# A change to a kernel

A Trainium2 kernel in Tile. Each change is traced through the code before it is run; then its result is given, and at the end why.

## The inputs

From the reference program:

~~~python
D_MODEL = 1024
BATCH = 1
SEQ = 1024
DEPTH = 2
HEAD_DIM = 64
N_HEADS_A = 8
N_HEADS_B = 8
N_KV_HEADS_B = 2
DILATED_BRANCHES = ((128, 1), (512, 4), (2048, 16))
WINDOW_B = 128
REL_BUCKETS = 32
REL_MAX_DIST = 1024
N_REL_HEADS = N_HEADS_A + N_HEADS_B
D_ATTN_IN = (3 * N_HEADS_A + N_HEADS_B + 2 * N_KV_HEADS_B) * HEAD_DIM
D_ATTN_OUT = (N_HEADS_A + N_HEADS_B) * HEAD_DIM
RWKV_HEAD = 64
RWKV_HEADS = D_MODEL // RWKV_HEAD
DECAY_LORA = 64
AAA_LORA = 64
GATE_LORA = 128
D_FF = 4 * D_MODEL
N_ATTN_LAYERS = (DEPTH + 1) // 2
N_RWKV_LAYERS = DEPTH // 2
NORM_EPS = 1e-6
GN_EPS = 64e-5
NEG_INF = -1e30
kernel_name = 'hybrid_dilated_swa_rwkv7_encoder'
F32 = jnp.float32
_drawn_inputs = setup_inputs
def setup_inputs(seed: int = 0) -> dict:
    key = jax.random.key(seed)
    ks = iter(jax.random.split(key, 40))
    def nrm(shape, scale):
        return scale * jax.random.normal(next(ks), shape, F32)
    NA, NR, D = N_ATTN_LAYERS, N_RWKV_LAYERS, D_MODEL
    return {
        'x': nrm((BATCH, SEQ, D), 1.0),
        'rel_table': nrm((REL_BUCKETS, N_REL_HEADS), 0.5),
        'norm_g': 1.0 + nrm((DEPTH, 4, D), 0.05),
        'attn_w_in': nrm((NA, D, D_ATTN_IN), D ** -0.5),
        'attn_sink': nrm((NA, N_HEADS_B), 0.5),
        'attn_w_out': nrm((NA, D_ATTN_OUT, D), D_ATTN_OUT ** -0.5),
        'rk_mu_prev': jax.random.uniform(next(ks), (NR, 6, D), F32, 0.0, 0.5),
        'rk_mu_next': jax.random.uniform(next(ks), (NR, 6, D), F32, 0.0, 0.5),
        'rk_w_r': nrm((NR, D, D), D ** -0.5),
        'rk_w_k': nrm((NR, D, D), D ** -0.5),
        'rk_w_v': nrm((NR, D, D), D ** -0.5),
        'rk_w_o': nrm((NR, D, D), D ** -0.5),
        'rk_k_k': 0.85 + nrm((NR, D), 0.05),
        'rk_k_a': 1.0 + nrm((NR, D), 0.05),
        'rk_r_k': nrm((NR, RWKV_HEADS, RWKV_HEAD), 0.1),
        'rk_gn_w': 1.0 + nrm((NR, D), 0.05),
        'rk_gn_b': nrm((NR, D), 0.02),
        'rk_w0': -2.0 + nrm((NR, 2, D), 1.0),
        'rk_w1': nrm((NR, 2, D, DECAY_LORA), D ** -0.5),
        'rk_w2': nrm((NR, 2, DECAY_LORA, D), 0.1 * DECAY_LORA ** -0.5),
        'rk_a0': nrm((NR, 2, D), 0.5),
        'rk_a1': nrm((NR, 2, D, AAA_LORA), D ** -0.5),
        'rk_a2': nrm((NR, 2, AAA_LORA, D), 0.5 * AAA_LORA ** -0.5),
        'rk_g1': nrm((NR, 2, D, GATE_LORA), D ** -0.5),
        'rk_g2': nrm((NR, 2, GATE_LORA, D), GATE_LORA ** -0.5),
        'mlp_w1': nrm((DEPTH, D, D_FF), D ** -0.5),
        'mlp_w2': nrm((DEPTH, D_FF, D), D_FF ** -0.5),
    }
def setup_inputs(seed=0):
    import zlib
    import numpy as np
    out = dict(_drawn_inputs(seed))
    spreads = {}
    factors = {'attn_sink': 8.0, 'rk_gn_b': 5.948, 'rk_w1': 5.927, 'rk_w2': 6.125}
    for name, (base, spread) in spreads.items():
        noise = np.random.default_rng([zlib.crc32(name.encode()), seed]).standard_normal(out[name].shape)
        drawn = base * np.exp(spread * noise) if base else spread * noise
        out[name] = __import__('jax').numpy.asarray(drawn.astype(out[name].dtype))
    for name, factor in factors.items():
        out[name] = (out[name] * factor).astype(out[name].dtype)
    return out
~~~

## The kernel

This version passes the check below. Parts that the changes do not touch are left out, as marked.

~~~python
import numpy as np
from contextlib import ExitStack
import concourse.bass as bass
import concourse.tile as tile
from concourse import mybir
F32 = mybir.dt.float32
F32R = mybir.dt.float32r
AF = mybir.ActivationFunctionType
ALU = mybir.AluOpType
AX = mybir.AxisListType
PSUM = bass.MemoryType.PSUM
DRAM = bass.MemoryType.DRAM
P = 128
T = 1024
D = 1024
FF = 4096
KT = D // P
# ... lines 18 to 20 left out
def fsl(i, n):
    return slice(i * n, (i + 1) * n)
class Ctx:
    pass
def setup_consts(tc, ctx, ap):
    nc = tc.nc
    g = Ctx()
    cp = ctx.enter_context(tc.tile_pool(name="consts", bufs=1))
# ... lines 29 to 42 left out
def norm_feed(tc, g, es, grow, put, bank=None):
    nc = tc.nc
    sp = es.enter_context(tc.tile_pool(name="nf", bufs=2, side="right"))
    if bank is None:
        pp = es.enter_context(tc.tile_pool(name="nfp", bufs=2, space=PSUM, side="right"))
        bank = lambda: pp.tile([P, 512], F32, tag="pt", name="pt")
    grow_t = sp.tile([P, D], F32, name="ngrow", bufs=1)
    nc.gpsimd.dma_start(out=grow_t, in_=grow.partition_broadcast(P))
    def feed(tt, h):
        un = sp.tile([P, D], F32, tag="un", name="un")
        ss = sp.tile([P, 1], F32, tag="ss", name="ss")
        nc.scalar.activation(un, h, AF.Square, scale=1.0 / 32, accum_out=ss)
        r = rstd_of(nc, g, sp, ss, "rs")
        nc.vector.scalar_tensor_tensor(out=un, in0=h, scalar=r, in1=grow_t, op0=ALU.mult, op1=ALU.mult)
# ... lines 57 to 62 left out
def split_u(tc, es, es_f, g, grow):
# ... lines 64 to 67 left out
    def put(tt, kts, ps):
        o = (slice(None), kts, fsl(tt, P))
        nc.scalar.activation(uhi[o], ps, AF.Copy)
# ... lines 71 to 76 left out
def split_w(nc, raw, hi, lo):
    nc.scalar.activation(hi, raw, AF.Copy)
# ... lines 79 to 86 left out
def factor(nc, term, blocks, x_tile, hi, lo, add, sub):
# ... lines 88 to 92 left out
    nc.scalar.activation(hi, x, AF.Copy)
    sub.tensor_tensor(out=lo, in0=x, in1=hi, op=ALU.subtract)
def mlp_u(tc, g, es_t, es_u, es_f, grow):
# ... lines 96 to 101 left out
    def put(tt, kts, ps):
        nc.scalar.activation(u[:, kts, fsl(tt, P)], ps, AF.Copy)
        if tt < 4 and kts.start == 0:
            hi, lo = (t[:, :, fsl(tt, P)] for t in r.t[2])
            nc.scalar.activation(hi, ps, AF.Copy)
# ... lines 107 to 126 left out
def mlp(tc, g, es_t, es_u, mu, mj, h_dram, w1, w2, grow, tail):
# ... lines 128 to 130 left out
    with ExitStack() as es:
        dp = es.enter_context(tc.tile_pool(name="m_hd", bufs=1, space=DRAM))
# ... lines 133 to 135 left out
        ps = [es.enter_context(tc.tile_pool(name=f"m_ps{i}", bufs=n, space=PSUM, side=s))
              for i, (n, s) in enumerate(((6, "left"), (2, "right")))]
# ... lines 138 to 167 left out
        hs, ch = {}, {}
        def run1(p, m, w):
            c = ch.setdefault(p, {})
# ... lines 171 to 175 left out
            if m in (2, 5):
                c[m] = p1.tile([P, 512], F32, tag=f"q{m}", name="q", bufs=2)
                nc.scalar.activation(c[m], bank, AF.Copy)
# ... lines 179 to 251 left out
        def take(m):
            for i, sign in Seven.TO[m]:
                for j in range(4):
                    a = acc[i][:, j]
                    if i not in begun:
                        nc.scalar.activation(a, banks[j], AF.Copy)
# ... lines 258 to 281 left out
        for s in range(cuts[-1], NP):
# ... lines 283 to 294 left out
            for h in range(2):
                for f in range(2):
                    for x, (hi, lo), e in ((w2s, t[1], pool), (hp, t[0], dve)):
                        x, hi, lo = x[s][:, f, fsl(h, 512)], hi[f][h], lo[f][h]
                        nc.scalar.activation(hi, x, AF.Copy)
# ... lines 300 to 302 left out
        rs = [p2t(n) for n in room[:2]]
        bk = {}
        def product(tt):
            bk[tt] = [pm() for _ in range(2)]
            n, o = tt // 4, fsl(tt % 4, P)
            for i, (a, b) in enumerate(fac):
                for f in range(2):
                    for h in range(2):
                        mm3(nc, bk[tt][h], a[0][f][n][:, o], a[1][f][n][:, o], b[0][f][h], b[1][f][h],
                            i + f == 0, i == len(fac) - 1 and f == 1)
        st = {}
        def sums(tt):
            if tt + 1 < TT:
                product(tt + 1)
            if tt >= 2:
                rs.append(p2t(room[tt % 4]))
            hr, sq = (rs[tt][:, i] for i in range(2))
# ... lines 320 to 322 left out
            for h in range(2):
                dve.tensor_tensor(out=y[h], in0=y[h], in1=bk[tt][h], op=ALU.add)
# ... lines 325 to 327 left out
        def residual(tt):
            hr, sq, y, r = st[tt]
            for h in range(2):
                o = fsl(h, 512)
                dve.scalar_tensor_tensor(out=sq[:, o], in0=y[h], scalar=r, in1=grow_t[:, o], op0=ALU.mult, op1=ALU.mult)
# ... lines 333 to 347 left out
def bias_tables(tc, es, ap, bd_a, bd_b):
    nc = tc.nc
    sp = es.enter_context(tc.tile_pool(name="bt", bufs=1))
    pp = es.enter_context(tc.tile_pool(name="btp", bufs=2, space=PSUM))
    dp = es.enter_context(tc.tile_pool(name="btd", bufs=1, space=DRAM))
    row = dp.tile([16, NA + WB], F32, name="bd_r")
    tab = sp.tile([33, 16], F32, name="tab")
# ... lines 355 to 357 left out
    oh = sp.tile([33, n], F32, name="oh")
    nc.sync.dma_start(out=oh, in_=ap["c_onehot"])
    st = sp.tile([16, n], F32, name="st")
    for c0 in range(0, n, 512):
        cn = min(512, n - c0)
        ps = pp.tile([P, 512], F32, tag="ps", name="ps")
# ... lines 364 to 366 left out
    for h in range(8):
        nc.sync.dma_start(out=bd_a[h], in_=row[h:h + 1, :NA].to_broadcast([P, NA]))
    for h in range(8):
        nc.sync.dma_start(out=bd_b[h], in_=row[8 + h:9 + h, NA:].to_broadcast([P, WB]))
def skew(bd, h, off, pitch, rows, cols):
    base = bd[h]
    return bass.AP(base.tensor, base.offset + off + rows - 1, [[pitch - 1, rows], [1, cols]])
def attention(tc, g, ap, ocd):
    nc = tc.nc
    with ExitStack() as es:
        dp = es.enter_context(tc.tile_pool(name="a_d", bufs=1, space=DRAM))
# ... lines 378 to 385 left out
        with ExitStack() as e2:
            pv = e2.enter_context(tc.tile_pool(name="a_v", bufs=1))
            pv2 = e2.enter_context(tc.tile_pool(name="a_v2", bufs=2))
# ... lines 389 to 396 left out
            for tt in range(TT):
                xt = pv2.tile([P, D], F32, tag="xt", name="xt", bufs=3)
                nc.sync.dma_start(out=xt, in_=ap["x"][fsl(tt, P), :])
                feed(tt, xt)
                vn = pv2.tile([P, VROW], F32, tag="vn", name="vn")
                for c0, cn in ((0, 384), (384, 256)):
                    ps = pp.tile([P, 512], F32, tag="ps", name="ps")
# ... lines 404 to 410 left out
        cp = es.enter_context(tc.tile_pool(name="a_c", bufs=2))
        qp = es.enter_context(tc.tile_pool(name="a_q", bufs=2))
        vp = es.enter_context(tc.tile_pool(name="a_vt", bufs=1))
        bp = es.enter_context(tc.tile_pool(name="a_b", bufs=2))
        sp = es.enter_context(tc.tile_pool(name="a_s", bufs=5))
# ... lines 416 to 430 left out
        def make_q(widx):
            qs = [qp.tile([P, T], F32R, tag=f"q{j}", name=f"q{j}") for j in range(2)]
            for half, ps in project(widx):
                for j in range(2):
                    a, b = fsl(j, HD), fsl(1 - j, HD)
                    o = qs[j][:, fsl(half, 512)]
                    nc.scalar.activation(o[a], ps[a], AF.Copy, scale=-0.125)
                    nc.vector.scalar_tensor_tensor(out=o[b], in0=ps[a], scalar=-0.125, in1=o[a],
                                                   op0=ALU.mult, op1=ALU.subtract)
            return qs
        def make_k(widx):
            ks = [qp.tile([P, T], F32R, tag=f"k{j}", name=f"k{j}") for j in range(2)]
            kl = [qp.tile([P, T], F32R, tag=f"kl{j}", name=f"kl{j}") for j in range(2)]
            for half, ps in project(widx):
                hs = fsl(half, 512)
                for j in range(2):
                    a, b = fsl(j, HD), fsl(1 - j, HD)
                    nc.scalar.activation(ks[j][a, hs], ps[a], AF.Copy)
                    nc.vector.tensor_tensor(out=kl[j][a, hs], in0=ps[a], in1=ks[j][a, hs], op=ALU.subtract)
                    nc.scalar.activation(ks[j][b, hs], ps[a], AF.Copy)
# ... lines 451 to 454 left out
        def banded(tiles, q, k, bias, vtile, vcols, mneg, sink=None, W=256):
            po = None
            for i, (qsl, ksl, blocks, boff) in enumerate(tiles):
# ... lines 458 to 463 left out
                s = sp.tile([P, W], F32, tag="S", name="S")
                nc.vector.tensor_tensor_reduce(out=s[:, :n], in0=ps[:, :n], in1=bias[:, boff:boff + n], scale=1.0,
                                               scalar=BIGNEG, op0=ALU.add, op1=ALU.min, accum_out=mneg[:, i:i + 1])
                if sink is not None:
# ... lines 468 to 471 left out
                st = sp.tile([P, W], F32, tag="ST", name="ST")
                for b in range(nb):
                    nc.tensor.transpose(pt[:, fsl(b, P)], s[:, fsl(b, P)], g.ident)
                nc.scalar.activation(st[:, :n], pt[:, :n], AF.Copy)
# ... lines 476 to 482 left out
        def normalise(po, j, n, out, dall):
# ... lines 484 to 487 left out
            nc.vector.tensor_tensor(out=out, in0=po[:, :n, o0:o0 + HD],
                                    in1=rec[:, :n].unsqueeze(2).to_broadcast([P, n, HD]), op=ALU.mult)
# ... lines 490 to 496 left out
        for pr in range(4):
# ... lines 498 to 514 left out
            qs = make_q(pr)
            ks = make_k(4 + pr)
            o1, o2, o3 = (op.tile([P, TT, 130], F32, tag=f"o{i}", name=f"o{i}") for i in (1, 2, 3))
            for j in range(2):
                h = 2 * pr + j
                q, k = qs[j], ks[j]
# ... lines 521 to 555 left out
            for w, o in zip(ws, os_):
                nc.vector.tensor_tensor(out=w, in0=w, in1=sm, op=ALU.mult)
            for i in range(3):
                e = nc.vector if i == 0 else nc.gpsimd
                for j in range(2):
                    e.tensor_tensor(out=os_[i][:, :, j], in0=os_[i][:, :, j],
                                    in1=ws[i][:, :, j].unsqueeze(2).to_broadcast([P, TT, HD]), op=ALU.mult)
# ... lines 563 to 573 left out
        nc.vector.tensor_scalar(out=nsk, in0=sk, scalar1=-1.0, scalar2=None, op0=ALU.mult)
# ... lines 575 to 579 left out
        for pr in range(4):
            qs = make_q(8 + pr)
# ... lines 582 to 584 left out
            for j in range(2):
# ... lines 586 to 591 left out
                for i0, po in banded(tb, qs[j], kb[kv], bb, vb, vcols, mneg, nsk[:, h:h + 1], 384):
# ... lines 593 to 597 left out
                    nc.vector.tensor_tensor(out=oc[:, sl, fsl(j, HD)], in0=po[:, :, o0:o0 + HD],
                                            in1=dall[:, sl].unsqueeze(2).to_broadcast([P, 4, HD]), op=ALU.mult)
            nc.sync.dma_start(out=ocd[4 + pr], in_=oc)
def mix_out(tc, g, layer, o_tile, w_dram, h_in, natural, sink):
    nc = tc.nc
    with ExitStack() as es:
# ... lines 604 to 619 left out
        def split(tt, hf):
# ... lines 621 to 627 left out
            nc.scalar.activation(oh[:, ks], src, AF.Copy)
# ... lines 629 to 649 left out
        for tt in range(TT):
# ... lines 651 to 663 left out
            if tt < lead:
                y, junk = junk, [ins[tt][0][:, fsl(i, 4)] for i in range(2)]
                for i in range(2):
                    nc.scalar.activation(y[i], banks[tt][i], AF.Copy)
# ... lines 668 to 671 left out
            for i in range(2):
                o = fsl(i, 512)
                nc.vector.scalar_tensor_tensor(out=sq[:, o], in0=y[i], scalar=r, in1=grow_t[:, o], op0=ALU.mult,
                                               op1=ALU.mult)
                nc.vector.tensor_tensor(out=hr[:, o], in0=hr[:, o], in1=sq[:, o], op=ALU.add)
            sink(tt, hr)
RC = 64
HC = 8
HT = RC * HC
XP = 2 * (65 + 2 * RC)
# ... lines 682 to 684 left out
def rwkv_u(tc, g, es, ap):
# ... lines 686 to 695 left out
    nc.gpsimd.tensor_scalar(out=r.c0, in0=r.c0, scalar1=-1.0, scalar2=1.0, op0=ALU.mult, op1=ALU.add)
    def put(tt, kts, ps):
        nc.scalar.activation(u[:, kts, 1 + tt * P:1 + tt * P + P], ps, AF.Copy)
    r.put = put
    return r
def rwkv_proj(tc, g, ap, ru, dr):
    nc = tc.nc
    with ExitStack() as es:
        u, mu, c0 = ru.u, ru.mu, ru.c0
        def pool(name, bufs, side="right", st=es, space=None):
            kw = {"space": space} if space else {"side": side}
            return st.enter_context(tc.tile_pool(name=name, bufs=bufs, reuse_waits="tile", **kw))
# ... lines 708 to 721 left out
        nc.gpsimd.tensor_scalar(out=oka, in0=par[:, KA_], scalar1=-1.0, scalar2=1.0, op0=ALU.mult, op1=ALU.add)
# ... lines 723 to 727 left out
        def e64(x):
            return x.rearrange("p (e c t) -> p e c t", c=2, t=RC)
        def mix(c, kt, half, p, tag, bufs):
            at = lambda k: u[:, kt, half * 512 + k:half * 512 + 512 + k]
            x = psd.get("x", p0).tile([P, 512], F32, tag="x", name="x")
            nc.scalar.activation(x, at(1), AF.Copy, scale=c0[:, c, kt:kt + 1])
            for i in range(2):
                nc.vector.scalar_tensor_tensor(out=x, in0=at(2 * i), scalar=mu[:, i, c, kt:kt + 1], in1=x,
                                               op0=ALU.mult, op1=ALU.add)
            xh = p.tile([P, 512], F32R, tag=tag + "h", name=tag + "h", bufs=bufs)
            xl = p.tile([P, 512], F32R, tag=tag + "l", name=tag + "l", bufs=bufs)
            nc.scalar.activation(xh, x, AF.Copy)
            nc.vector.tensor_tensor(out=xl, in0=x, in1=xh, op=ALU.subtract)
            return xh, xl
        def stream(x_of, w, cols, tags, done):
            n = (cols.stop - cols.start) // P
            banks = [psd.get(t, pp).tile([P, 512], F32, tag=t, name="mm") for t in tags]
            for kt in range(KT):
# ... lines 746 to 750 left out
                nc.scalar.activation(whi, wr, AF.Copy)
# ... lines 752 to 759 left out
        def together(*streams):
            while next(streams[0], streams) is not streams:
# ... lines 762 to 773 left out
        def quad(x, pr, half):
            return x[pr // 2][:, pr % 2, ..., fsl(half, 512)] if len(x[0].shape) == 3 else x[pr // 2][:, pr % 2, :, fsl(half, 512)]
        def r_done(half):
            def done(pr, ps):
                o = po.tile([P, 512], F32, tag="o", name="o")
                nc.scalar.activation(o, ps, AF.Copy)
                nc.sync.dma_start(out=quad(dr.rk, pr, half)[:, 0], in_=o)
            return done
        ks, kks = {}, {}
        def k_done(half):
            def done(pr, ps):
                ks[pr, half] = pa.tile([P, 512], F32, tag="k", name="k", bufs=8)
                nc.scalar.activation(ks[pr, half], ps, AF.Copy)
            return done
        def v_done(half):
            def done(pr, ps):
                y = po.tile([P, 512], F32, tag="y", name="y")
                nc.sync.dma_start(out=y, in_=quad(yb, pr, half))
                o = po.tile([P, 512], F32, tag="o", name="o")
                nc.scalar.activation(o, ps, AF.Copy)
                nc.sync.dma_start(out=quad(dr.v, pr, half), in_=o)
                nc.gpsimd.tensor_tensor(out=y, in0=y, in1=o, op=ALU.mult)
                nc.sync.dma_start(out=quad(dr.y, pr, half), in_=y)
            return done
        def hidden(c, i, half):
            tgt = (tw, ta)[i]
            hs = fsl(half, 512)
            def done(_, ps):
                th = ph.tile([P, 512], F32, tag="th", name="th")
                nc.scalar.activation(th, ps, AF.Tanh if i == 0 else AF.Copy)
# ... lines 804 to 829 left out
        class Side:
# ... lines 831 to 840 left out
            def step(self):
                self.run = [x for x in self.run if next(x, 0) is None]
                for x in (self.new.pop(0) if self.new else ()):
                    if next(x, 0) is None:
                        self.run.append(x)
                return bool(self.new or self.run)
            def norm(self, nh, pr):
# ... lines 848 to 852 left out
                rs = pa.tile([P, 4, 2], F32, tag="rs", name="rs")
                flat = rs.rearrange("p c h -> p (c h)")
                nc.vector.tensor_scalar(out=flat, in0=ps[:, 0:8], scalar1=1e-24, scalar2=None, op0=ALU.max)
                nc.gpsimd.tensor_tensor(out=flat, in0=flat, in1=g.mhalf.to_broadcast([P, 8]), op=ALU.pow)
                yield
                ps = sm()
                for c in range(4):
                    for h in range(2):
                        nc.tensor.matmul(ps[fsl(h, 64), fsl(c, P)], lhsT=rs[:, c, h:h + 1].to_broadcast([P, 64]), rhs=g.ident,
                                         start=True, stop=True)
                nc.vector.scalar_tensor_tensor(out=kk, in0=ks[pr, nh], scalar=par[:, KK_, pr:pr + 1], in1=ps,
                                               op0=ALU.mult, op1=ALU.mult)
                nc.sync.dma_start(out=quad(dr.rk, pr, nh)[:, 1], in_=kk)
            def unit(self, w, nh, pr, d):
# ... lines 867 to 871 left out
                if d == 0:
# ... lines 873 to 875 left out
                    nc.sync.dma_start(out=w.r, in_=quad(dr.rk, pr, nh)[:, 0])
                flat = pa.tile([P, HC * 65], F32, tag="cs", name="cs", bufs=2)
                cs = flat.rearrange("p (e c t) -> p e c t", e=4, c=2)
                xo = pa.tile([P, 4, 2, 2, RC], F32, tag="xo", name="xo", bufs=2)
# ... lines 880 to 887 left out
                nc.vector.tensor_tensor_scan(out=flat, data0=m65, data1=flat, initial=0.0, op0=ALU.mult, op1=ALU.add)
                nc.vector.scalar_tensor_tensor(out=an, in0=a, scalar=-1.0, in1=rev(e64(kk)), op0=ALU.mult, op1=ALU.mult)
                nc.vector.tensor_scalar(out=a, in0=a, scalar1=par[:, KA_, pr:pr + 1], scalar2=oka[:, pr:pr + 1],
                                        op0=ALU.mult, op1=ALU.add)
                nc.gpsimd.tensor_tensor(out=a, in0=a, in1=rev(e64(k)), op=ALU.mult)
# ... lines 893 to 900 left out
                nc.scalar.activation(o, ps, AF.Copy)
                nc.sync.dma_start(out=quad(dr.g[d], pr, nh), in_=o)
                yield
                kr = pa.tile([P, 512], F32, tag="kr", name="kr", bufs=2)
                nc.vector.scalar_tensor_tensor(out=e64(kr), in0=rev(a), scalar=par[:, RK_, pr:pr + 1], in1=e64(w.r),
                                               op0=ALU.mult, op1=ALU.mult)
                ps = sm("s1")
                sd.last = nc.tensor.matmul(ps, lhsT=blk, rhs=kr, start=True, stop=True).ins
                yield
                if d == 0:
                    w.y = pa.tile([P, 512], F32, tag="y", name="y")
                nc.vector.tensor_tensor(out=w.y if d == 0 else kr, in0=ps, in1=o, op=ALU.mult)
                if d == 1:
                    nc.gpsimd.tensor_tensor(out=w.y, in0=w.y, in1=kr, op=ALU.add)
                    nc.sync.dma_start(out=quad(yb, pr, nh), in_=w.y)
        yb = dr.yb
        with ExitStack() as es_h:
            ph = pool("r_h", 2, "left", es_h)
            psd.update({n: pool(f"r_p{n}", b, st=es_h, space=PSUM) for n, b in (("s0", 1), ("s1", 1), ("x", 2))})
            for half in range(2):
                together(main(0, 0, half, 0, r_done(half)), gate_hidden(5, half))
                together(main(0, 0, half, 1, r_done(half)), hidden(1, 0, half), hidden(4, 1, half))
            del psd["x"]
        with ExitStack() as es_a:
            pa = pool("r_a", 2, "left", es_a)
            psd.update({n: pool(f"r_p{n}a", c, st=es_a, space=PSUM) for n, c in (("s0", 3), ("s1", 1))})
            sd = Side()
            def beside(main, n):
                acc = 0
                while True:
                    with (tc.issue_after(sd.last) if sd.last is not None else ExitStack()):
                        if next(main, 0) is not None:
                            return
                    acc += n
                    while acc >= 1:
                        sd.step()
                        acc -= 1
            pace = (1, 1, 1, 1.5)
            for half in range(2):
                for part in range(2):
                    beside(main(2, 1, half, part, k_done(half)), pace[2 * half + part - 1])
                    sd.part(half, range(4 * part, 4 * part + 4))
            beside(main(3, 2, 0, 0, v_done(0)), pace[3])
            while sd.step():
                pass
        for half, part in ((0, 1), (1, 0), (1, 1)):
            for _ in main(3, 2, half, part, v_done(half)):
                pass
def rwkv_scan(tc, g, ap, dr, yd):
    nc = tc.nc
    NS = T // P
    NX = 4 * (65 + 2 * RC)
    with ExitStack() as es:
        def pool(name, bufs, side="right", space=None):
            kw = {"space": space} if space else {"side": side}
            return es.enter_context(tc.tile_pool(name=name, bufs=bufs, reuse_waits="tile", **kw))
        NQ = 9
        sl = {}
        def slots(side, *ns):
            for n in ns:
                sl[n] = pool(f"s_q{n}", 1, side)
        slots("right", 3, 4)
        t2 = pool("s_2", 2)
        hp = pool("s_h", 3)
        lp = pool("s_l", 1)
        slots("right", 5, 6, 7)
        cp = pool("s_c", 1, "left")
        t1 = pool("s_1", 1, "left")
        te = pool("s_e", 2, "left")
        ip = pool("s_i", 1, "left")
        slots("left", 0, 1, 2, 8)
        psC = pool("s_pc", 1, space=PSUM)
        psA = pool("s_pa", 2, space=PSUM)
        psB = pool("s_pb", 1, space=PSUM)
        consts = {}
        for n in ("ones64", "center", "amask"):
            consts[n] = cp.tile([P, P], F32, name=n)
            nc.sync.dma_start(out=consts[n], in_=ap["c_" + n])
        par = cp.tile([P, 2, KT], F32, name="par")
        nc.sync.dma_start(out=par, in_=ap["rk_par"][:, 3:5])
        GW_, GB_ = 0, 1
        gneps = cp.tile([P, 1], F32, name="gneps")
        nc.vector.memset(gneps, GN_EPS)
        dp = es.enter_context(tc.tile_pool(name="s_d", bufs=2, space=DRAM))
        hbd = [[t1.tile([P, P], F32, name=f"h{d}{i}") for i in range(2)] for d in range(4)]
        yst = [t1.tile([P, 2, RC], F32, name=f"y{d}") for d in range(4)]
        for x in sum(hbd, []):
            nc.gpsimd.memset(x, 0.0)
        chs = [psC.tile([P, 512], F32, name=f"c{d}") for d in range(4)]
        for x in chs:
            nc.vector.memset(x, 0.0)
        bk = t1.tile([P, 4, 2, 2, RC], F32, name="bk")
        for j in range(2):
            nc.gpsimd.memset(bk[fsl(1 - j, 64), :, j], 0.0)
        def psa():
            return psA.tile([P, 512], F32, tag="A", name="A")
        def psb():
            return psB.tile([P, 512], F32, tag="B", name="B", bufs=1)
        def psl():
            return psB.tile([P, 512], F32, tag="L", name="L", bufs=1)
        def c64(x):
            return x.rearrange("p (c t) -> p c t", t=RC)
        def tokens(d, e, n):
            return slice(e * P, (e + n) * P) if d == 0 else slice((NS - e - n) * P, (NS - e) * P)
        def ordered(x, d):
            return (x if d == 0 else x[:, :, ::-1]).rearrange("p q (c t) -> p q c t", t=RC)
        def quad(x):
            return x.rearrange("p (q c) t -> p q c t", q=2)
        class Batch:
            def __init__(self, b):
                self.b, self.m, self.half = b, b // 2, b % 2
                self.slots = [Ctx() for _ in range(4)]
                self.xt = [None, None]
                self.nd = dp.tile([2, 32, 64, 64], F32, tag="nd", name="nd")
                self.xd = dp.tile([3, 2, 32, 32, 32], F32, tag="xd", name="xd")
        def prep(q, i):
# ... lines 1017 to 1023 stand in the diff
                x = te.tile([P, NX], F32, tag="x", name="x")
                nc.sync.dma_start(out=x, in_=dr.x[d][q.m][:, e, :])
                rk = te.tile([P, 2, 2, P], F32, tag="rk", name="rk")
                nc.sync.dma_start(out=rk, in_=dr.rk[q.m][:, :, :, tokens(d, e, 1)])
                cs = x[:, 0:260].rearrange("p (q c t) -> p q c t", q=2, c=2)
                a, kd = (x[:, 260:].rearrange("p (q k c t) -> p q k c t", q=2, k=2, c=2)[:, :, k] for k in range(2))
                ipr = te.tile([P, 4, RC], F32, tag="ipr", name="ipr", bufs=1)
                nc.scalar.activation(quad(ipr), cs[..., 1:65], AF.Exp, scale=KAPPA)
                nc.scalar.activation(cs, cs, AF.Exp, scale=-KAPPA)
                nc.gpsimd.tensor_copy(w.pc[d].rearrange("p (q c) -> p q c", q=2), cs[..., 64])
                zr = w.zr[d]
                nc.vector.tensor_tensor(out=quad(zr[:, :, 0]), in0=cs[..., 0:64], in1=ordered(rk[:, :, 1], d),
                                        op=ALU.mult)
                nc.vector.tensor_tensor(out=quad(zr[:, :, 1]), in0=cs[..., 1:65], in1=ordered(rk[:, :, 0], d),
                                        op=ALU.mult)
                for j in range(2):
                    rows = fsl(j, 64)
                    nc.vector.tensor_tensor(out=quad(bk[rows, :, j, j]), in0=kd[rows], in1=quad(ipr[rows]), op=ALU.mult)
                    nc.gpsimd.tensor_tensor(out=quad(bk[rows, :, j, 1 - j]), in0=a[rows], in1=quad(ipr[rows]), op=ALU.mult)
                yield
                for j in range(2):
                    ps = psa()
# ... lines 1046 to 1054 stand in the diff
                    ps = psa()
                    for u in range(4):
                        nc.tensor.transpose(ps[:, fsl(u, RC)], bk[rows, u, j].rearrange("p a b -> p (a b)"),
                                            g.ident[rows, rows])
                    nc.scalar.activation(w.bn[d][:, :, j, :], c64(ps[:, 0:4 * RC]), AF.Copy)
                if d == 1:
# ... lines 1061 to 1067 stand in the diff
            for i in range(2):
                nc.sync.dma_start(out=nb[fsl(i, 64)], in_=q.nd.rearrange("j u s t -> (j u) s t")[:, fsl(i, 32), fsl(i, 32)])
            tmp = ip.tile([P, 512], F32, tag="xtmp", name="xtmp")
            yield
            for t in range(30, 0, -1):
                n = 31 - t
                tv = tmp[:, :t * n].rearrange("p (a b) -> p a b", b=n)
                nc.vector.tensor_tensor(out=tv, in0=nb[:, 0:t, t:t + 1].to_broadcast([P, t, n]),
                                        in1=nb[:, t:t + 1, t + 1:32].to_broadcast([P, t, n]), op=ALU.mult)
                li = nc.vector.tensor_tensor(out=nb[:, 0:t, t + 1:32], in0=nb[:, 0:t, t + 1:32], in1=tv, op=ALU.add)
                if t % 2 == 0:
                    yield
            q.inv = li
            nc.gpsimd.memset(nb.rearrange("p s t -> p (s t)")[:, ::33], 1.0)
            nc.sync.dma_start(out=q.xd[0:2].rearrange("i j u s t -> (i j u) s t"), in_=nb)
            for th in range(2):
                xbt = ip.tile([P, 512], F32, tag="xtmp", name="xbt")[0:64].rearrange("p (t s) -> p t s", s=32)
                nc.scalar.activation(xbt, nb[0:64, :, fsl(th, 16)].transpose([0, 2, 1]), AF.Copy)
                nc.sync.dma_start(out=q.xd[2].rearrange("j u t s -> (j u) t s")[:, fsl(th, 16)], in_=xbt)
            for hf in range(2):
                xt = q.xt[hf] = ip.tile([P, 16, 32], F32, tag="xt", name="xt", bufs=2)
                for j in range(2):
# ... lines 1090 to 1096 stand in the diff
        def post(q, i):
            e = 4 * q.half + i
            w, xt = q.slots[i], q.xt[i // 2]
            w.sv = lp.tile([P, 2, 4, 2, RC], F32, tag="sv", name="sv", bufs=3)
            sv = w.sv.rearrange("p d u j t -> p (d u) j t")
            ps = psb()
            for d in range(2):
                x = te.tile([P, 2, P], F32, tag="v", name="v")
                nc.sync.dma_start(out=x, in_=dr.v[q.m][:, :, tokens(d, e, 1)])
                if d == 1:
                    vr = te.tile([P, 2, P], F32, tag="v", name="vr")
                    nc.gpsimd.tensor_copy(vr, x[:, :, ::-1])
                    x = vr
                for u in range(4):
                    for j in range(2):
                        rows = fsl(j, 64)
                        nc.tensor.matmul(ps[rows, fsl(4 * d + u, RC)], lhsT=x[:, u // 2, fsl(u % 2, RC)],
                                         rhs=consts["center"][:, rows], start=True, stop=True)
            for j in range(2):
                nc.scalar.activation(sv[fsl(j, 64), :, j, :], c64(ps[fsl(j, 64)]), AF.Copy)
                nc.gpsimd.memset(sv[fsl(1 - j, 64), :, j, :], 0.0)
            yield
            af = w.af.rearrange("p d u j t -> p (d u) j t")
            ps = psb()
            psv = ps[:, 0:256].rearrange("p (u t) -> p u t", t=32)
            qs = ip.tile([P, 8, 32], F32, tag="qs", name="qs")
# ... lines 1123 to 1129 stand in the diff
                nc.scalar.activation(qs[r2], psv[r2], AF.Copy)
            yield
            ps = psb()
            psv = ps[:, 0:256].rearrange("p (u t) -> p u t", t=32)
# ... lines 1134 to 1143 stand in the diff
            w.ot = t2.tile([P, 2, 2, 2, RC], F32, tag="ot", name="ot")
            for c in range(2):
                for pr in range(2):
                    for d in range(2):
                        with tc.high_priority(600 if q.b == 0 and i == 0 else 50):
                            ci = 2 * pr + d
                            u = 2 * pr + c
                            zr, bn, af, pc, sv = w.zr[d][:, u], w.bn[d][:, u], w.af[:, d, u], w.pc[d], w.sv[:, d, u]
                            h = hs[ci]
                            ch = chs[ci]
                            last = q.half == 1 and i == 3 and c == 1
                            y = yst[ci]
# ... lines 1156 to 1174 stand in the diff
                                                     start=True, stop=True)
                                hn = hbd[ci][c]
                                if h is None:
                                    nc.vector.tensor_scalar(out=hn, in0=ch[:, 256:384], scalar1=pc[:, u:u + 1], scalar2=None,
                                                            op0=ALU.mult)
                                else:
                                    nc.vector.scalar_tensor_tensor(out=hn, in0=ch[:, 256:384], scalar=pc[:, u:u + 1], in1=hd,
# ... lines 1182 to 1194 stand in the diff
        def finish(q, i):
            e = 4 * q.half + i
            m = q.m
            w = q.slots[i]
            nat = [tokens(d, e, 1) for d in range(2)]
            gt = t2.tile([P, 2, 2, P], F32, tag="gt", name="gt", bufs=1)
            y = t2.tile([P, 2, 2, P], F32, tag="y", name="y", bufs=1)
            for d in range(2):
                nc.sync.dma_start(out=gt[:, d], in_=dr.g[d][m][:, :, nat[d]])
                nc.sync.dma_start(out=y[:, d], in_=(yh[m % 2] if q.half else dr.y[m])[:, :, nat[d]])
            ot = w.ot.rearrange("p d q c t -> p d q (c t)")
            sq = t2.tile([P, 2, 2, P], F32, tag="osq", name="osq", bufs=1)
            flat = sq.rearrange("p d q t -> p (d q t)")
            nc.scalar.activation(sq, ot, AF.Square)
            ps = psl()
            nc.tensor.matmul(ps, lhsT=consts["ones64"], rhs=flat, start=True, stop=True)
            yield
            nc.scalar.activation(flat, ps, AF.Ln, bias=gneps)
            nc.scalar.activation(flat, flat, AF.Exp, scale=-0.5)
            for pr in range(2):
                n = 2 * m + pr
                nc.vector.scalar_tensor_tensor(out=ot[:, :, pr], in0=ot[:, :, pr], scalar=par[:, GW_, n:n + 1],
                                               in1=sq[:, :, pr], op0=ALU.mult, op1=ALU.mult)
                nc.vector.scalar_tensor_tensor(out=gt[:, :, pr], in0=ot[:, :, pr], scalar=par[:, GB_, n:n + 1],
                                               in1=gt[:, :, pr], op0=ALU.add, op1=ALU.mult)
            nc.gpsimd.tensor_tensor(out=y, in0=y, in1=gt, op=ALU.add)
            for d in range(2):
                to = yd[2 * m:2 * m + 2, :, nat[d]].rearrange("q p t -> p q t") if q.half else yh[m % 2][:, :, nat[d]]
                nc.sync.dma_start(out=to, in_=y[:, d])
            yield
        yh = [dp.tile([P, 2, T], F32, name=f"yh{i}", bufs=1) for i in range(2)]
        class Bulk:
            def __init__(self):
                self.l = []
            def add(self, *gens):
                self.l.extend(gens)
            def step(self):
                while self.l:
                    if next(self.l[0], self) is not self:
                        return True
                    self.l.pop(0)
                return False
            def drain(self):
                while self.step():
                    pass
        def first(q):
            while q.xt[0] is None:
                next(q.gi)
                yield
        bs = [Batch(0)]
        b1, b2, b3 = Bulk(), Bulk(), Bulk()
        for i in range(4):
            b1.add(prep(bs[0], i))
        gi = invert(bs[0])
        with tc.high_priority(1500):
            b1.drain()
            for x in gi:
                if bs[0].xt[0] is not None:
                    break
        b1.add(post(bs[0], 0))
        b1.drain()
        for G in range(4, NQ - 1):
            if G % 4 == 0:
                bs.append(Batch(G // 4))
            b1.add(prep(bs[G // 4], G % 4))
        b1.drain()
        NB = KT
        hs = None
        for G in range(4 * NB):
            b, i = G // 4, G % 4
            q = bs[b]
            if i == 0 and b % 2 == 0:
                hs = [None] * 4
            g2 = G + NQ - 1
            if G == 0:
                q.gi = gi
            if i == 0 and b + 1 < NB:
                bn = bs[b + 1]
                bn.gi = invert(bn)
            if g2 < 4 * NB:
# ... lines 1275 to 1301 left out
def rwkv(tc, g, ap, es_u, ru, h_in, layer_out):
    with ExitStack() as es:
        dp = es.enter_context(tc.tile_pool(name="r_d", bufs=1, space=DRAM))
        dr = Ctx()
        quad = lambda n, *s: [dp.tile([P, *s], F32, name=f"{n}_{m}") for m in range(KT // 2)]
        dr.yb = quad("yb", 2, T)
        dr.x = [quad(f"x{d}", T // P, 2 * XP) for d in range(2)]
        dr.rk, dr.v, dr.y = quad("rk", 2, 2, T), quad("v", 2, T), quad("y", 2, T)
        dr.g = [quad(f"g{d}", 2, T) for d in range(2)]
# ... lines 1311 to 1378 left out
def trunk(tc, ap, out):
    nc = tc.nc
    rows = lambda a: a.rearrange("(t p) d -> p t d", p=P)
    with ExitStack() as es:
        g = setup_consts(tc, es, ap)
        dp = es.enter_context(tc.tile_pool(name="resid", bufs=1, space=DRAM))
# ... lines 1385 to 1412 left out
        layer_out(0, lambda tt: ocd[:, :, tt, :].rearrange("k p c -> p k c"), ap["w_out"], rows(ap["x"]), h[0], True, tail0)
        es_f.close()
        rwkv(tc, g, ap, es_r, ru, h[1], lambda o_tile: layer_out(
            1, o_tile, ap["w_o"], h[1], h[2], False,
            lambda bank: lambda tt, t: nc.sync.dma_start(out=rows(out)[:, tt, :], in_=t)))
# ... lines 1418 to 1430 left out
~~~

## The check

Each version is built for the chip and then run in the instruction-level simulator with its race detector on. The run must end, and the outputs must be finite and agree with the reference within bounds. A version can fail by a data race, a semaphore race, a deadlock, NaN or inf, wrong values, a read of memory that it has not written, or a refusal by the build. The simulator fills memory that was never written with NaN and refuses most reads of bytes that still belong to an earlier tile. Tile gives a tile its slot at its first write; tiles of one tag take their slots in the order in which the code first writes them, while other ready work may be reordered; a deadlock over slots is found when the kernel is built.

## Change 1, to the kernel above

~~~diff
--- before.py
+++ after.py
@@ -1017,7 +1017,7 @@
             e = 4 * q.half + i
             w = q.slots[i]
             sp = sl[(0, 1, 2, 8, 3, 4, 5, 6, 7)[(4 * q.b + i) % NQ]]
-            w.af = sp.tile([P, 2, 4, 2, P], F32, tag="af", name="af")
+            w.af = sp.tile([P, 2, 4, 4, RC], F32, tag="af", name="af")
             w.zr, w.bn = ([sp.tile([P, 4, 2, RC], F32, tag=f"{n}{d}", name=f"{n}{d}") for d in range(2)] for n in ("zr", "bn"))
             w.pc = [sp.tile([P, 4], F32, tag=f"pc{d}", name=f"pc{d}") for d in range(2)]
             for d in range(2):
@@ -1046,9 +1046,10 @@
                     for u in range(4):
                         nc.tensor.matmul(ps[:, fsl(u, P)], lhsT=bk[:, u, j].rearrange("p a b -> p (a b)"),
                                          rhs=zr[:, u].rearrange("p a b -> p (a b)"), start=True, stop=True)
-                    o = w.af[:, d, :, j, :]
-                    mask = consts["amask"].unsqueeze(1).to_broadcast([P, 4, P])
-                    nc.vector.tensor_tensor(out=o, in0=ps.rearrange("p (u t) -> p u t", t=P), in1=mask, op=ALU.mult)
+                    o = w.af[:, d, :, 1 - j:3 + j:1 + 2 * j, :]
+                    mask = consts["amask"].rearrange("p (a t) -> p a t", a=2).unsqueeze(1).to_broadcast([P, 4, 2, RC])
+                    nc.vector.tensor_tensor(out=o, in0=ps.rearrange("p (u a t) -> p u a t", a=2, t=RC), in1=mask,
+                                            op=ALU.mult)
                     yield
                 for j in range(2):
                     rows = fsl(j, 64)
@@ -1061,7 +1062,7 @@
                     afv = w.af.rearrange("p d c j t -> p (d c) j t")
                     for j in range(2):
                         nc.sync.dma_start(out=q.nd[j, fsl(i, 8)].transpose([1, 0, 2]),
-                                          in_=afv[fsl(1 - j, 64), :, j, 0:64])
+                                          in_=afv[fsl(1 - j, 64), :, 1 - j, :])
                 yield
         def invert(q):
             nb = ip.tile([P, 32, 32], F32, tag="nb", name="nb")
@@ -1090,7 +1091,7 @@
                     for i in (2 * hf, 2 * hf + 1):
                         afv = q.slots[i].af.rearrange("p d c j t -> p (d c) j t")
                         for k in range(2):
-                            nc.sync.dma_start(out=afv[fsl(2 - 2 * j + k, 32), :, j, fsl(k, 32)],
+                            nc.sync.dma_start(out=afv[fsl(2 - 2 * j + k, 32), :, 1 - j, fsl(k, 32)],
                                               in_=q.xd[k, j, fsl(i, 8)].transpose([1, 0, 2]))
                     nc.sync.dma_start(out=xt[fsl(2 - 2 * j, 32)], in_=q.xd[2, j, fsl(hf, 16)].transpose([1, 0, 2]))
                 yield
@@ -1123,7 +1124,7 @@
             for u in range(8):
                 for j in range(2):
                     r1, r2 = fsl(2 - 2 * j, 32), fsl(3 - 2 * j, 32)
-                    nc.tensor.matmul(psv[r2, u, :], lhsT=af[r1, u, j, 32:64], rhs=xt[r1, i % 2 * 8 + u, :], start=True,
+                    nc.tensor.matmul(psv[r2, u, :], lhsT=af[r1, u, 1 - j, 32:64], rhs=xt[r1, i % 2 * 8 + u, :], start=True,
                                      stop=True)
             for j in range(2):
                 r2 = fsl(3 - 2 * j, 32)
@@ -1134,10 +1135,10 @@
             for u in range(8):
                 for j in range(2):
                     r1, r2 = fsl(2 - 2 * j, 32), fsl(3 - 2 * j, 32)
-                    nc.tensor.matmul(psv[r1, u, :], lhsT=qs[r2, u, :], rhs=af[r2, u, j, 32:64], start=True, stop=True)
+                    nc.tensor.matmul(psv[r1, u, :], lhsT=qs[r2, u, :], rhs=af[r2, u, 1 - j, 32:64], start=True, stop=True)
             for j in range(2):
                 r1 = fsl(2 - 2 * j, 32)
-                nc.scalar.activation(af[r1, :, j, 32:64], psv[r1], AF.Copy)
+                nc.scalar.activation(af[r1, :, 1 - j, 32:64], psv[r1], AF.Copy)
             yield
         def scan(q, i, hs, side):
             w = q.slots[i]
@@ -1156,19 +1157,18 @@
                             if h is not None and not last:
                                 hd = hp.tile([P, P], F32, tag=f"hd{ci}", name=f"hd{ci}", bufs=1)
                                 nc.scalar.activation(hd, h, AF.Copy, scale=pc[:, u:u + 1])
-                            rs = [fsl(1 - j, 64) for j in range(2)]
-                            for j in range(2):
-                                nc.tensor.matmul(ch[rs[j], fsl(j, 64)], lhsT=af[:, j, 0:64], rhs=sv[:, j, :],
-                                                 start=True, stop=h is None)
+                            az = af[:, 0:2].rearrange("p j t -> p (j t)")
+                            nc.tensor.matmul(ch[:, 0:P], lhsT=az, rhs=sv.rearrange("p j t -> p (j t)"),
+                                             start=True, stop=h is None)
                             if h is not None:
                                 for j in range(2):
-                                    nc.tensor.matmul(ch[rs[j], fsl(j, 64)], lhsT=zr[:, 0, :], rhs=h[:, fsl(j, 64)],
+                                    nc.tensor.matmul(ch[fsl(1 - j, 64), fsl(j, 64)], lhsT=zr[:, 0, :], rhs=h[:, fsl(j, 64)],
                                                      start=False, stop=True)
-                            nc.scalar.activation(y.rearrange("p j t -> p (j t)"), ch[:, 0:P], AF.Copy)
-                            for j in range(2):
-                                nc.tensor.matmul(ch[rs[j], 192:256], lhsT=af[:, j, 0:64], rhs=y[:, j], start=True, stop=True)
-                            nc.vector.tensor_copy(sv[64:128, 0, :], ch[64:128, 192:256])
-                            nc.scalar.activation(sv[0:64, 1, :], ch[0:64, 192:256], AF.Copy)
+                            nc.scalar.activation(y[64:128, 0], ch[64:128, 0:64], AF.Copy)
+                            nc.scalar.activation(y[0:64, 1], ch[0:64, 64:128], AF.Copy)
+                            nc.tensor.matmul(ch[:, 384:512], lhsT=az, rhs=y.rearrange("p j t -> p (j t)"), start=True, stop=True)
+                            nc.vector.tensor_copy(sv[64:128, 0, :], ch[64:128, 384:448])
+                            nc.scalar.activation(sv[0:64, 1, :], ch[0:64, 448:512], AF.Copy)
                             if not last:
                                 for j in range(2):
                                     nc.tensor.matmul(ch[fsl(j, 64), 256 + 64 * j:320 + 64 * j], lhsT=bn[:, j, :], rhs=sv[:, j, :],
@@ -1182,13 +1182,10 @@
                                                                    op0=ALU.mult, op1=ALU.add)
                                 hs[ci] = hn
                             for j in range(2):
-                                nc.tensor.matmul(ch[fsl(j, 64), 128:192], lhsT=sv[:, j, :], rhs=af[:, j, 64:128],
+                                nc.tensor.matmul(ch[fsl(j, 64), 128:192], lhsT=sv[:, j, :], rhs=af[:, 2 + j, :],
                                                  start=True, stop=h is None)
                             if h is not None:
-                                for j in range(2):
-                                    rows = fsl(j, 64)
-                                    nc.tensor.matmul(ch[rows, 128:192], lhsT=h[:, rows], rhs=zr[:, 1, :], start=False,
-                                                     stop=True)
+                                nc.tensor.matmul(ch[:, 128:192], lhsT=h, rhs=zr[:, 1, :], start=False, stop=True)
                             o = w.ot[:, 0, pr, c, :] if d == 0 else w.ot[:, 1, pr, 1 - c, ::-1]
                             nc.scalar.activation(o, ch[:, 128:192], AF.Copy)
                         side()
~~~

### Trace

1. Hunks in order.
- `prep`, allocation: `w.af` goes from `[P, 2, 4, 2, P]` to `[P, 2, 4, 4, RC]`, tag "af".
- `prep`, masked write: the output becomes `w.af[:, d, :, 1 - j:3 + j:1 + 2 * j, :]`, with a 4-D view of the mask and of `ps`.
- `prep`, store to `q.nd`: reads slot `1 - j`.
- `invert`: the DMA writes back into slot `1 - j`.
- `post`: two matmul reads and one activation write use slot `1 - j`.
- `scan`, first half: one 128-column matmul into `ch[:, 0:P]`; `y` is written in two quarters; one matmul into `ch[:, 384:512]` replaces two into columns 192:256; the `sv` copies follow it.
- `scan`, output: slot `2 + j`, and one matmul with `lhsT=h`.

2. Size of `af`. Before: 2·4·2·128 = 2048 fp32 elements, 8192 bytes per partition. After: 2·4·4·64 = 2048 elements, the same 8192. The slot pools do not grow.

3. Slot map. For j = 0 the slice is `1:3:1`, slots 1 and 2; for j = 1 it is `0:4:3`, slots 0 and 3. With a = 0 the z half and a = 1 the r half, z sits at 1 − j and r at 2 + j. Each side is `[128, 4, 2, 64]`: `ps` splits 512 into 4·2·64 and the mask 128 into 2·64. One PSUM input and one SBUF input on VectorE, with an SBUF output, is a legal pairing. All four slots are written over d and j.

4. Do the users of the old `0:64` and `64:128` columns all follow? The `q.nd` store reads `afv[fsl(1 - j, 64), :, 1 - j, :]`, `[64, 8, 64]`, the former z columns. In `invert`, `fsl(k, 32)` inside slot 1 − j covers the same two blocks of 32. In `post`, `32:64` inside slot 1 − j is the former z columns 32 to 63, for both reads and for the write. The rearrangements to `p (d u) j t` stay valid with four slots. The scan's final read of `64:128` becomes `af[:, 2 + j, :]`. The map is consistent.

5. First scan matmul. `az` joins slots 0 and 1, adjacent, as 128 columns: columns 0:64 are z of j = 1, columns 64:128 z of j = 0. So `ch[64:128, 0:64]` is z0 against `sv[:, 0]` and `ch[0:64, 64:128]` is z1 against `sv[:, 1]`, the same quarters as `rs[j]` before. The other two quarters now receive cross products, where previously they kept the zero from `nc.vector.memset(x, 0.0)` over `chs`. Are the operands written? `sv` gets its `fsl(j, 64)` rows by the activation and the rest by `nc.gpsimd.memset(sv[fsl(1 - j, 64), :, j, :], 0.0)`, so all of it is.

6. Accumulation when `h` exists. The full matmul has `start=True`, sets the bits for columns 0:128 over all four quadrants, then two `start=False` matmuls add into the diagonal-opposite quarters. The Trainium skill's PSUM page says a matmul without the first flag adds where the bit is set, so these add. No other group is open in that bank between them. The sums are right.

7. Copy to `y`. Before, `y.rearrange("p j t -> p (j t)")` was the output of one activation over all 128 partitions and 128 columns, so every byte was written, with zeros in two quarters. Now:
`nc.scalar.activation(y[64:128, 0], ch[64:128, 0:64], AF.Copy)`
`nc.scalar.activation(y[0:64, 1], ch[0:64, 64:128], AF.Copy)`
Dropping the cross products is needed for the value, since the other quarters should be zero. Who writes `y[0:64, 0]` and `y[64:128, 1]`?

8. Search for that writer. `y = yst[ci]`, and `yst = [t1.tile([P, 2, RC], F32, name=f"y{d}") for d in range(4)]`. The setup memsets that follow cover `sum(hbd, [])`, `chs`, and parts of `bk`; `yst` is in none of them. `finish` has its own `y` from `t2`. Within `scan`, the only writes are the two activations above. The driver's tail (lines 1275 to 1301) is left out, but no printed line writes these quarters.

9. The reader, first trip: G = 0, `hs = [None] * 4`, ci = 0, c = 0. The matmul is
`nc.tensor.matmul(ch[:, 384:512], lhsT=az, rhs=y.rearrange("p j t -> p (j t)"), start=True, stop=True)`.
The moving operand is all 128 partitions by 128 columns of `yst[0]`. Partitions 0:64 of columns 0:64 and partitions 64:128 of columns 64:128 are unwritten. Contraction runs over all partitions, so no zero in `az` would hide them: a NaN times zero is still NaN. The old pair also took `y[:, j]` on all partitions, but after a full write.

10. Which form does it take? `t1` is a left-side pool opened after attention and the projection have used and closed SBUF pools. `yst[0]` takes its bytes at its first write, and the untouched quarters either still carry an earlier tile's bytes, which the simulator refuses to read, or were never written and hold NaN. Both are a read of bytes this tile never received. Later trips repeat it: the two activations write only the same quarters, so c = 1, the middle batches and the last never fill the rest.

11. Remaining places, briefly. Columns 384:512 were unused in the bank and end at 512 fp32, the 2 KiB limit; the two `sv` copies take its correct quarters. `lhsT=h`: `hn` comes whole from `ch[:, 256:384]`, whose off-diagonal quarters keep the setup zero, and `ch[:, 128:192]` has its bits set by both j halves, so one 128-row matmul equals the two it replaces.

12. Weighing. The `af` renumbering closes everywhere and the PSUM regrouping is sound. The change from a full to a quartered write of `y` removes the only initialisation of half of each `yst` tile, while the matmul reads the whole tile. That happens on every schedule, at the first scan step. The forecast is a failure by a read of unwritten or stale SBUF.

Verdict before the run: it reads memory that it has not written, or goes out of bounds (chance of passing: 4 in 100).

### Result

The version read memory that it had not written, or went out of bounds.

~~~text
RuntimeError: Attempt to read data for sbuf tensor y0_17480 (id: 3053) accessed memory that's potentially conflicting with
  - tw0_12544 (line 725, 
~~~

## Trying a fix

Steps 7 to 10 found this fault. The message's `y0_17480` (id 3053) is `yst[0]`; its two quarters left unwritten still overlap `tw0_12544`, from line 725, where the text is cut. The repair must zero each `yst` tile once, since the scan writes only the other quarters.

~~~diff
--- before.py
+++ after.py
@@ -985,5 +985,5 @@
         hbd = [[t1.tile([P, P], F32, name=f"h{d}{i}") for i in range(2)] for d in range(4)]
         yst = [t1.tile([P, 2, RC], F32, name=f"y{d}") for d in range(4)]
-        for x in sum(hbd, []):
+        for x in sum(hbd, []) + yst:
             nc.gpsimd.memset(x, 0.0)
         chs = [psC.tile([P, 512], F32, name=f"c{d}") for d in range(4)]
~~~

The memset now covers all four `yst` tiles before the scan, and no printed line of `scan` touches the two zero quarters again, so the wide matmul reads only owned, finite bytes. No tile or space is added. The remaining risk is a fault hidden behind this one. Success is likely. Chance of passing: 88 in 100.

The patched version passed the check.

The run confirms that zeroing the four `yst` tiles once closes the fault; the patched version was not run on a chip. The patch cures the fault: the wide matmul now contracts true zeros. It gives up no part of the change, only adding four setup memsets. No printed line shows another place to mend.

## Why change 1 failed

The rule is the check's own: it refuses most reads of bytes that still belong to an earlier tile, and this matmul's read is among them. The earlier kernel was protected by one full copy, `nc.scalar.activation(y.rearrange("p j t -> p (j t)"), ch[:, 0:P], AF.Copy)`, which filled `y[0:64, 0]` and `y[64:128, 1]` with the zeros of `nc.vector.memset(x, 0.0)` over `chs`.

The fault lies in the values too. `sv` takes `ch[64:128, 384:448]`, which contracts `y[0:64, 0]` with written rows of `az`, so stale bytes would enter the result. A chip would be harmed: wrong numbers and no error (not run).

The trace in hindsight. The forecast was right. Steps 7 to 9 decided it.

Step 11 is false in "`hn` comes whole from `ch[:, 256:384]`": that holds only where `h is None`; otherwise the code adds `in1=hd`, the scaled `h`. Its conclusion stands, and needs no zeros: the two old matmuls `lhsT=h[:, rows]` together cover all columns of `h`.

Step 10 left stale bytes or NaN open; the message settles it as an earlier tile's bytes. Its claim that the projection's pools had closed rests on left-out calls. Step 8 rests partly on the left-out driver tail, and said so; the failure and the pass of the patched version agree with it.

To carry over. When a full-tile copy is narrowed to the parts that matter, check whether a later instruction still reads the whole tile, and whether any other write gives the dropped parts the values that it needs.
